# A change to a kernel

A Trainium2 kernel in raw Bass. Each change is traced through the code before it is run; then its result is given, and at the end why.

## The inputs

From the reference program:

~~~python
D_MODEL = 1024
BATCH = 1
SEQ = 512
DEPTH = 2
N_MEM = 256
HEAD_DIM = 64
MIX_WIDTH = 3 * D_MODEL // 4
MIX_HEADS = MIX_WIDTH // HEAD_DIM
MEM_HEADS = 4
MEM_WIDTH = MEM_HEADS * HEAD_DIM
NSA_KV_GROUPS = 4
NSA_GROUP_SIZE = MIX_HEADS // NSA_KV_GROUPS
KV_WIDTH = NSA_KV_GROUPS * HEAD_DIM
CMP_BLOCK = 32
CMP_STRIDE = 16
CMP_HIDDEN = 2 * HEAD_DIM
SEL_BLOCK = 64
SEL_TOPN = 16
WINDOW = 512
NSA_Q_BLOCK = 64
FORCE_SCORE = 1.0e4
NSA_IN = MIX_WIDTH + 6 * KV_WIDTH + 3 * MIX_HEADS + MEM_WIDTH
DECAY_LORA = 64
ICLR_LORA = 64
GATE_LORA = 160
RW_SHIFT = 3 * MIX_WIDTH + DECAY_LORA + ICLR_LORA + GATE_LORA
RW_IN = RW_SHIFT + MEM_WIDTH
GN_EPS = 64e-5
FFN_HIDDEN = -(-8 * D_MODEL // (3 * 256)) * 256
N_NSA = (DEPTH + 1) // 2
N_RWKV = DEPTH // 2
RMS_EPS = 1e-6
NEG_INF = -1e30
DEPTH_2 = 1
MEM_LEN = 256
D_MIX = D_MODEL
SSD_DIM = D_MIX // 2
SSD_HEAD_DIM = 64
SSD_HEADS = SSD_DIM // SSD_HEAD_DIM
SSD_GROUPS = 2
SSD_STATE = 64
CONV_K = 4
CHUNK = 128
SB_HEAD_DIM = 64
def setup_inputs(seed=0):
    out = dict(first_inputs(seed))
    for name, value in second_inputs(seed + 1).items():
        if name != "x":
            out[name + "_2"] = value
    return out
def setup_inputs(seed=0):
    import zlib
    import numpy as np
    out = dict(_drawn_inputs(seed))
    spreads = {}
    factors = {'norm_mem': 7.57,
     'rw_w2': 8.0,
     'rw_k_k': 2.924,
     'rw_lnx_b': 5.107,
     'norm_mix_g_2': 2.809,
     'conv_b_2': 4.397,
     'ssd_norm_g_2': 6.049,
     'sb_norm_g_2': 5.12,
     'norm_xa_g_2': 8.0,
     'norm_mem_g_2': 8.0,
     'norm_ff_g_2': 10.319,
     'final_g_2': 8.081}
    for name, (base, spread) in spreads.items():
        noise = np.random.default_rng([zlib.crc32(name.encode()), seed]).standard_normal(out[name].shape)
        drawn = base * np.exp(spread * noise) if base else spread * noise
        out[name] = __import__('jax').numpy.asarray(drawn.astype(out[name].dtype))
    for name, factor in factors.items():
        out[name] = (out[name] * factor).astype(out[name].dtype)
    return out
~~~

## The kernel

This version passes the check below. Parts that the changes do not touch are left out, as marked.

~~~python
import math
from contextlib import ExitStack
import numpy as np
import concourse.bass as bass
from concourse import mybir
F32 = mybir.dt.float32
F16 = mybir.dt.float16
BF16 = mybir.dt.bfloat16
ALU = mybir.AluOpType
ACT = mybir.ActivationFunctionType
AX = mybir.AxisListType
P = 128
D = 1024
KC = D // P
S = 512
TT = S // P
# ... lines 17 to 43 left out
AHEAD = 2
FF_SCALE = 1.0 / 8
HS = 1.0 / 16
# ... lines 47 to 49 left out
NBANK = 4
# ... lines 51 to 64 left out
class Tile:
    def __init__(self, n, eng, order):
        self.n, self.bank, self.eng, self.order = n, n % NBANK, eng, order
        self.split = None
def block_stack(nc, a, out, upto=None):
    ctx = ExitStack()
    with ctx:
# ... lines 72 to 75 left out
        xT = sb("xT", [P, KC, S])
# ... lines 77 to 83 left out
        ntmp = sb("ntmp", [P, 2, S])
        ident = sb("ident", [P, P])
# ... lines 86 to 101 left out
        cols = sb("cols", [P, 320])
# ... lines 103 to 116 left out
        bank = [banks[:, i, :] for i in range(8)]
# ... lines 118 to 127 left out
        acc_full = sem("acc_full")
# ... lines 129 to 134 left out
        cols_ready = sem("cols_ready")
# ... lines 136 to 160 left out
        d_sq = sem("d_sq")
        d_sum = sem("d_sum")
# ... lines 163 to 247 left out
        def tile(eng):
            t = Tile(len(tiles), eng, order[eng])
            order[eng] += 1
            tiles.append(t)
            return t
# ... lines 253 to 271 left out
        def until_tile(p, t):
            p["read" if "m" in p else "until"] = (acc_full, t.n + 1)
            if "m" in p:
                t.split = p["m"]
        vec = {}
        vec_dmas = []
        nrow = [0]
        def vrow(name, src, n):
            vec[name] = nrow[0]
# ... lines 281 to 289 left out
        for nm in ("final_norm", "final_g_2"):
# ... lines 291 to 314 left out
        def col(name, j, p0=0, p1=P):
            return cols[p0:p1, vec[name] + j:vec[name] + j + 1]
        MUC = lambda j: cols[:, (vec["rw_mu"] + j if j < 20 else MU20):(vec["rw_mu"] + j if j < 20 else MU20) + 1]
# ... lines 318 to 323 left out
        x_tiles = [tile("va"[k % 2]) for k in range(KC // 2)]
        vec_tile = tile("v")
        x_tiles += [tile("va"[k % 2]) for k in range(KC // 2)]
        for p in x_panels:
            until_tile(p, x_tiles[-1])
        dcount = dict(j=0, p=0, b=0, sq=0, add=0)
        def deferred(src, dst, gain, accs, n=S, k=KC, eps_col=0, rows=None, colr=None, gains=None):
            dn = dict(bias=eps[:, eps_col:eps_col + 1],
                      src=src, dst=dst, gain=gain, accs=accs, n=n, k=k, eps=eps_col, rows=rows, colr=colr, gains=gains,
                      sem=d_lo, c=dcount["b"], q0=dcount["sq"], a0=dcount["add"], r=dcount["j"], p=dcount["p"])
# ... lines 334 to 341 left out
        def feature_tile(w, c, width, h, eng, n=S, k=KC, m=P):
            t = tile(eng)
# ... lines 344 to 348 left out
        def token_tile(w, c, width, h, tts, eng, k=KC):
            t = tile(eng)
            v = bank[t.bank][:, 0:len(tts) * width].rearrange("p (t w) -> p t w", t=len(tts))
            mm = [(v[:, i, :], [(h[b_][:, kk, tt * P:tt * P + P], w[a_][:, kk, c:c + width], w, kk) for kk in range(k)
                                for b_, a_ in ((0, "hi"), (0, "lo"), (1, "hi"))])
                  for i, tt in enumerate(tts)]
# ... lines 355 to 357 left out
        acc_a, acc_b = blk(52)[:, 0, :], blk(53)[:, 0, :]
# ... lines 359 to 364 left out
        n1a = deferred(xT, hT, ("norm1", 0), [acc_a], rows=rsb[:, :], colr=rcol[:, 0:TT])
# ... lines 366 to 385 left out
        mem_tiles = [tile("va"[k % 2]) for k in range(KC // 2)]
# ... lines 387 to 393 left out
        cmp_hid = [tile("v") for _ in range(2)]
# ... lines 395 to 411 left out
        cmp_res = [tile("v") for _ in range(2)]
        nsa_q, nsa_rest = nsa_jobs, []
# ... lines 414 to 421 left out
        for c0, v_ in ((MIX + 3 * KV, vs), (MIX + 5 * KV, vw)):
            w = columns(wn, c0, KV)
            for i in range(2):
                t, mm, v = token_tile(w, 0, KV, hT, range(2 * i, 2 * i + 2), "va"[i % 2])
                nsa_rest.append((t, mm, v_[:, 2 * i:2 * i + 2, :], v, range(2 * i, 2 * i + 2)))
        nsa_jobs = nsa_q + nsa_rest
# ... lines 428 to 459 left out
        for c in range(6):
            ob = bank[6 + c % 2]
            heads = [6 * (c // 3) + c % 3, 6 * (c // 3) + 3 + c % 3]
            for i in QORDER:
                for kind, (kT_, v_) in enumerate(((ksT, vs), (kwT, vw))):
# ... lines 465 to 467 left out
                    group((20, 22, 24, 6), (40, 42, 48), N=N, gates=[gates[:, i, g0 + 3 * w:g0 + 3 * w + 1] for w in range(2)],
                          first=([(ob[s_, :], vcb[:, h // R1, :], PTc[0:NCMP, h, :]) for h, s_ in zip(heads, sides)]
                                 if i == QORDER[0] and kind == 0 else None),
                          units=[dict(q=[x[s_, c, i * P:i * P + P] for x in qT], k=[x[s_, c // 3, 0:N] for x in kT_], D=dd,
                                      o=ob[s_, i * P:i * P + P], start=False, slope=slopes[h],
                                      v=[v_[:, t, h // R1 * HD:h // R1 * HD + HD] for t in range(i + 1)])
                                 for h, s_ in zip(heads, sides)],
# ... lines 475 to 497 left out
        def residual_half(w_dram, h, k, hf):
            ts = [tile("v") for _ in range(4)]
# ... lines 500 to 521 left out
        def swiglu(l):
            nm = deferred(xT, hF, ("norm2", l * KC), [acc_a], rows=rsb[:, :])
# ... lines 524 to 536 left out
        n1b = deferred(xT, hT, ("norm1", KC), [acc_a], rows=rsb[:, :])
        ffn[0].append(n1b)
        tzr = ntmp
# ... lines 540 to 550 left out
        rp_tiles = [{} for _ in range(JP)]
# ... lines 552 to 611 left out
        EARLY = NBANK
# ... lines 613 to 632 left out
        mem2_tiles = [tile("va"[k % 2]) for k in range(KC // 2)]
# ... lines 634 to 643 left out
        for b in range(2):
            w = columns(a["w_xv_2"][0], b * M, M)
            t, mm, v = token_tile(w, 0, M, mn2, range(2), "va"[b % 2])
            mem2_jobs.append((t, mm, vx[:, :, b * M:b * M + M], v, range(2)))
        ffn[1][2].append(residual_half(a["w_ffn_out"][1], hid, FT, 1))
        n1f = deferred(xT, hT, ("norm_mix_g_2", 0), [acc_a, acc_b], rows=r1row, colr=rcol[:, 0:TT], gains=("final_norm", 0))
# ... lines 650 to 666 left out
        for c0, dst, sc in ((1288, q2, HD ** -0.5), (1800, k2, 1.0)):
            if dst is k2:
                xd_tiles = [tile("v") for _ in range(4)]
                bt_tile = tile("a")
                ac_tile = tile("v")
                gram_tiles = [tile("va"[i]) for i in range(2)]
# ... lines 673 to 677 left out
        for b in range(2):
            w = columns(wi2, 2312 + b * M, M)
            for i in range(2):
                t, mm, v = token_tile(w, 0, M, hT, range(2 * i, 2 * i + 2), "va"[i % 2])
# ... lines 682 to 702 left out
        n2b = deferred(xT, hF, ("norm_xa_g_2", 0), [acc_a], eps_col=1, rows=rsb[:, :])
# ... lines 704 to 721 left out
        n2c = deferred(xT, hF, ("norm_ff_g_2", 0), [acc_a], eps_col=1, rows=rsb[:, :])
        ff1_jobs = []
        for b in range(16):
            w = columns(a["w_ff1_2"][0], b * M, M)
            for c in range(2):
                t, mm, v = feature_tile(w, c * P, P, hF, "v")
                ff1_jobs.append((t, mm, 2 * b + c, v))
        ff2_halves = [residual_half(a["w_ff2_2"][0], hid, FFT, hf) for hf in range(2)]
# ... lines 730 to 736 stand in the diff
                for w, k0, kk in ps:
                    if w is ps[-1][0]:
                        until_tile(w, ts[-1])
                    else:
                        nread += 1
                        w["read"] = (panel_read, nread)
        def read_out(eng, ts):
            for e, s_ in (("v", evac_v), ("a", evac_a)):
                n = [t.order for t in ts if t.eng == e]
                if n:
                    eng.wait_ge(s_, max(n) + 1)
        def done(t):
            return evac_v if t.eng == "v" else evac_a
        def splits_until(m, now):
            while m >= len(splits):
                m -= 1
            while m > now and splits[m]["n"] - NSLOT > splits[now]["n"]:
                m -= 1
            return m
        def chained(eng, s_):
            n = [0]
            def link(ins):
                n[0] += 1
                ins.then_inc(s_, 1)
                eng.wait_ge(s_, n[0])
# ... lines 762 to 766 left out
        RC_A = Steps(rc_a, "tokb", "tokk", "tokv", *[f"y{l}{h}" for l in range(1, 6) for h in range(2)])
        RS_T = Steps(rs_t, "x", "u", "y", "s")
        RS_V = Steps(rs_v, "x", "y", "s")
        jobs_of = lambda jobs: [j[0] for j in jobs]
        block = ctx.enter_context(nc.Block())
        @block.sync
        def _(sp):
            for p in panels:
                if p["n"] >= NSLOT:
# ... lines 776 to 782 stand in the diff
            o = out.rearrange("z (t p) d -> p (z t) d", p=P)
            for tt in range(TT):
                read_out(sp, [t for t, tt_, _ in out_tiles if tt_ == tt])
                sp.dma_start(o[:, tt, :], out_sb[:, tt, :]).then_inc(out_sent, 16)
            sp.wait_ge(out_sent, 16 * TT)
        @block.gpsimd
        def _(pool):
            link = chained(pool, chain_p)
            ms = nc.gpsimd.memset
# ... lines 792 to 796 left out
            link(ms(ident[:], 0.0))
            link(aff(out=ident[:], in_=ident[:], compare_op=ALU.not_equal, fill=1.0, base=0, pattern=[[-1, P]],
# ... lines 799 to 803 left out
            link(ms(nones[:], -1.0))
            for i, e in enumerate((EPS1, EPS2, EPS_GN, 1.0, 1e-24)):
                link(ms(eps[:, i:i + 1], e))
            for gp in range(2):
                for r in range(3):
                    for gg in range(2):
                        h = 3 * (2 * gp + gg) + r
                        x = 6 * gg + 3 * gp + r
# ... lines 812 to 820 stand in the diff
                            pool.wait_ge(d_sum, u)
                        nc.gpsimd.tensor_tensor(acc, acc, ntmp[:, u % 2, 0:dn["n"]], ALU.add).then_inc(d_sum, 1)
                        u += 1
            sums(n1a)
            sums(mem_norm[0])
            link(ms(zeros[:], 0.0))
            link(ms(blockones[:], 0.0))
            for hf in range(2):
# ... lines 829 to 869 left out
            sums(ffn[0][0])
            sums(n1b)
# ... lines 872 to 890 left out
            link(nc.gpsimd.tensor_copy(ident16, ident[:]))
# ... lines 892 to 894 left out
            sums(ffn[1][0])
            sums(mem2_norm)
            sums(n1f)
            read_out(pool, xd_tiles)
# ... lines 899 to 919 left out
            pool.wait_ge(sf_y, TT)
            for k in range(4):
                nc.gpsimd.tensor_tensor(yS[:, k, :], yS[:, k, :], zT[:, k, :], ALU.mult).then_inc(ssd_gated, 1)
            pool.wait_ge(ssd_gated, 4)
            pool.wait_ge(ssd_root, 1)
            for k in range(4):
                nc.gpsimd.tensor_tensor(zT[:, k, :], yS[:, k, :], rsb[:, :], ALU.mult).then_inc(ssd_scaled, 1)
            sums(nsb)
# ... lines 928 to 934 stand in the diff
            seen = set()
            def opened(t):
                if t.n >= NBANK:
                    read_out(pe, [tiles[t.n - NBANK]])
            def arrived(w):
                if w["n"] not in seen:
                    seen.add(w["n"])
                    if "m" in w:
# ... lines 943 to 945 left out
            def products(t, sums, nm=None):
                opened(t)
                for v, prods in sums:
# ... lines 949 to 956 left out
                last.then_inc(acc_full, 1)
            def turned(t, views):
                opened(t)
                for v, src in views:
                    last = nc.tensor.transpose(v, src, ident[0:src.shape[0], 0:src.shape[0]])
                last.then_inc(acc_full, 1)
            def row_sums(dn):
                pe.wait_ge(d_sum, dn["a0"] + (dn["k"] - 1) * len(dn["accs"]))
                for i, acc in enumerate(dn["accs"]):
                    if dn["rows"] is not None:
                        last = mm(bank[(4, 6)[i]][:, 0:dn["n"]], ones[:], acc, start=True, stop=True)
                    if dn["colr"] is not None:
                        for tt in range(dn["n"] // P):
                            c = 8 * i + tt
                            last = mm(bank[5][:, c:c + 1], acc[:, tt * P:tt * P + P], ones[:, 0:1], start=True, stop=True)
                last.then_inc(d_part, 1)
            def gemm(jobs, nm=None, sums=None, at=0, then={}):
                for n, j in enumerate(jobs):
                    products(j[0], j[1], nm)
                    if n == at and sums is not None:
                        row_sums(sums)
                    if n in then:
                        then[n]()
            def split_sum(halves, h0):
                for hf, ts, ps, h in halves:
                    if hf == 1 and halves is ffn[1][2]:
                        gemm(mem2_jobs, mem2_norm, mem2_norm)
                    for t in ts:
                        opened(t)
                    for w, k0, kk in ps:
# ... lines 987 to 989 left out
                        for c, t in enumerate(ts):
# ... lines 991 to 994 left out
                            if w is ps[-1][0]:
                                last.then_inc(acc_full, 1)
# ... lines 997 to 1007 left out
            def attention(name):
# ... lines 1009 to 1015 left out
                def turn(g):
# ... lines 1017 to 1023 left out
                    for w in range(2):
                        for t in range(g["N"] // P):
                            last = nc.tensor.transpose(bank[4 + w][:, t * P:t * P + P], g["P"][w][:, t * P:t * P + P], ident[:])
# ... lines 1027 to 1054 left out
            pe.wait_ge(ident_ready, 1)
            arrived(x_panels[0])
            arrived(x_panels[1])
            for k, t in enumerate(x_tiles):
                if k == KC // 2:
                    pe.wait_ge(vec_in, 16 * len(vec_dmas))
                    vb = bank[vec_tile.bank]
                    turned(vec_tile, [(vb[:, 0:P], rows[:, 0, :]), (vb[:, P:2 * P], rows[:, 1, :]),
# ... lines 1063 to 1069 stand in the diff
                turned(t, [(bank[t.bank][:, (2 * kk + tt) * P:(2 * kk + tt) * P + P],
                            mem_panel["v"][:, tt, (2 * k + kk) * P:(2 * k + kk) * P + P]) for kk in range(2) for tt in range(2)])
            pe.wait_ge(cols_ready, 1)
            for j in range(2):
                w, t = cmp_panels[j], cmp_hid[j]
                opened(t)
                arrived(w)
                pe.wait_ge(cmp_pos, 2 * j + 2)
# ... lines 1078 to 1080 left out
                last.then_inc(acc_full, 1)
            gemm(mem_jobs[0], mem_norm[0], mem_norm[0])
            gemm(mem_jobs[1], mem_norm[1])
            for j in range(2):
                t = cmp_res[j]
                opened(t)
# ... lines 1087 to 1096 left out
                last.then_inc(acc_full, 1)
# ... lines 1098 to 1107 left out
            def cmp_turned(xs):
                pe.wait_ge(cmp_w, 1)
                for x in xs:
                    if x >= 4:
                        pe.wait_ge((cmp_pt, cmp_ptv)[x % 2], (x - 4) // 2 + 1)
                    for i in range(TT):
                        last = nc.tensor.transpose(bank[4 + x % 4][0:NCMP, i * P:i * P + P], CU[:, i * H1 + x, :], ident[:])
                    last.then_inc(cmp_t, 1)
            gemm([gate_job])
            gemm(nsa_rest, then={1: cmp_scores, 6: lambda: cmp_turned(cmp_turns[0]),
# ... lines 1118 to 1120 left out
            read_out(pe, jobs_of(nsa_jobs))
# ... lines 1122 to 1127 left out
            gemm(wo_jobs[0])
            def swiglu_pe(f):
                nm, jobs, halves, h0, then = f
                for g_, u_, j in jobs:
                    products(g_[0], g_[1], nm)
                    if j == 0:
                        row_sums(nm)
                    products(u_[0], u_[1])
                if f is ffn[1]:
                    arrived(mem2_panel)
                    for k, t in enumerate(mem2_tiles):
                        turned(t, [(bank[t.bank][:, (2 * kk + tt) * P:(2 * kk + tt) * P + P],
                                    mem2_panel["v"][:, tt, (2 * k + kk) * P:(2 * k + kk) * P + P])
                                   for kk in range(2) for tt in range(2)])
# ... lines 1142 to 1163 left out
            def mem_turn(g):
# ... lines 1165 to 1168 left out
                for w in range(2):
                    for t in range(2):
                        last = nc.tensor.transpose(bank[6][:, w * M + t * P:w * M + t * P + P], g["P"][w][:, t * P:t * P + P], ident[:])
# ... lines 1172 to 1206 left out
            gemm(rw_jobs, n1b, n1b, then={i: lambda i=i: rw_pieces(i) for i in range(len(rw_jobs))})
# ... lines 1208 to 1210 left out
            read_out(pe, [rp_tiles[-1]["b"]])
# ... lines 1212 to 1229 left out
            def tok(c, src, b_, turn=lambda hs: ident[hs, hs]):
# ... lines 1231 to 1235 left out
            def wo_mem(early):
                for t, v, prods in early:
                    opened(t)
# ... lines 1239 to 1317 left out
            for t, sums_, _, v in wo_jobs[1][0:EARLY]:
                for i, p in enumerate(sums_[0][1]):
                    last = mm(v, p[0], p[1], start=False, stop=(i == 3 * JP - 1), skip_group_check=True)
                last.then_inc(acc_full, 1)
            gemm(wo_jobs[1][EARLY:])
            swiglu_pe(ffn[1])
            gemm(z_jobs, n1f, n1f)
            gemm(conv_jobs)
            gemm([dt_job])
            def ssd_tokens():
                pe.wait_ge(conv_a, 12)
                for c, t in enumerate(xd_tiles):
                    turned(t, [(bank[t.bank][:, k * P:k * P + P], xbc[:, k, c * P:c * P + P]) for k in range(4)])
                turned(bt_tile, [(bank[bt_tile.bank][:, c * P:c * P + P], xbc[:, 4, c * P:c * P + P]) for c in range(4)])
                pe.wait_ge(sd_v, 1)
                opened(ac_tile)
                mm(bank[ac_tile.bank][:, 0:32], triu[:], small[:, 1, :], start=True, stop=True)
                mm(bank[ac_tile.bank][:, 32:64], ones[:], small[:, 1, :], start=True, stop=True).then_inc(acc_full, 1)
                for g, t in enumerate(gram_tiles):
                    opened(t)
# ... lines 1338 to 1340 left out
                    last.then_inc(acc_full, 1)
            gemm(qkv_jobs, then={3: ssd_tokens})
            read_out(pe, xd_tiles + [bt_tile, ac_tile])
            read_out(pe, jobs_of(qkv_jobs))
# ... lines 1345 to 1426 left out
            if n3 == 0:
                pe.wait_ge(sb_out, NP)
            gemm(wout_jobs[0], nssd, then={n3 - 1: lambda: pe.wait_ge(sb_out, NP)})
            gemm(wout_jobs[1], nsb, nsb)
            gemm(xq_jobs, n2b, n2b)
            read_out(pe, jobs_of(xq_jobs))
            attention("xa")
            pe.wait_ge(att_out, nout[0])
# ... lines 1435 to 1445 stand in the diff
            link = chained(act, chain_a)
            at = [0]
            def split_to(m):
                while at[0] <= m:
                    w = splits[at[0]]
                    act.wait_ge(landed[w["slot"]], w["level"])
                    if at[0] >= NSPLIT:
                        act.wait_ge(*splits[at[0] - NSPLIT]["read"])
                    A(w_hi[:, at[0] % NSPLIT, 0:w["size"]], wring[:, w["slot"], 0:w["size"]], ACT.Copy).then_inc(split_hi, 1)
                    at[0] += 1
            def tile_in(t):
                if t.split is not None:
                    split_to(splits_until(t.split + AHEAD, t.split))
                act.wait_ge(acc_full, t.n + 1)
            def copy_out(t, dst, v, scale=1.0):
                tile_in(t)
                A(dst, v, ACT.Copy if isinstance(scale, float) else ACT.Identity, scale=scale).then_inc(evac_a, 1)
# ... lines 1463 to 1469 stand in the diff
                    to = acc
                    if k:
                        u = nsquare[0]
                        nsquare[0] += 1
                        to = ntmp[:, u % 2, 0:dn["n"]]
                        if u >= 2:
                            act.wait_ge(d_sum, u - 1)
                    A(to, dn["src"][:, k, 0:dn["n"]], ACT.Square,
                      scale=col(dn["gains"][0], k) if i else 1.0).then_inc(d_sq, 1)
            def root(dn):
# ... lines 1480 to 1491 left out
                if dn in (n1a, mem_norm[0], mem2_norm):
                    link(last)
                    last = A(dn["colr"], dn["colr"], ACT.Copy, scale=1.0 / HS)
                return last
            def prepare(dn, ready):
                for k in range(dn["k"]):
                    ready(k)
                    high(dn, k)
                    square(dn, k)
            def added(jobs):
                def ready(k):
                    t = jobs[k][0]
                    split_to(splits_until(t.split + AHEAD, t.split))
                    act.wait_ge(evac_v, t.order + 1)
                return ready
            def added_split(halves):
                def ready(k):
                    if k % 4 == 0:
                        for w, _, _ in halves[k // 4][2]:
                            split_to(splits_until(w["m"] + AHEAD, w["m"]))
                    act.wait_ge(evac_v, halves[k // 4][1][k % 4].order + 1)
                return ready
            def by_token(t, dst, v, tts, c0=0):
                tile_in(t)
                for i, tt in enumerate(tts):
                    last = A(dst[:, i, :], v[:, i, :], ACT.Identity, scale=rcol[:, c0 + tt:c0 + tt + 1])
                last.then_inc(evac_a, 1)
            def plain(jobs, then={}, n0=0):
                nlist = n0
                for i, (t, _, dst, v, sc) in enumerate(jobs):
                    split_to(splits_until(t.split + AHEAD, t.split))
# ... lines 1523 to 1526 left out
                    elif t.eng == "a":
# ... lines 1528 to 1554 left out
                    if i < g1:
                        probs(groups[i])
                    if g0 <= i - TO_TURN < g1:
                        copy(groups[i - TO_TURN])
                    if i - TO_VALUES >= g0:
                        output(groups[i - TO_VALUES])
            def exp_ln():
                nc.scalar.preload_act_table_set("natural_log_exp_and_others")
            act.wait_ge(rows_clear, 1)
# ... lines 1564 to 1579 stand in the diff
                split_to(splits_until(t.split + AHEAD, t.split))
            for k, t in enumerate(mem_tiles):
                if t.eng == "a":
                    copy_out(t, memT[:, 2 * k:2 * k + 2, :], bank[t.bank][:].rearrange("p (k m) -> p k m", k=2))
            prepare(mem_norm[0], lambda k: read_out(act, [mem_tiles[k // 2]]))
            prepare(mem_norm[1], lambda k: None)
            split_to(mem_jobs[0][0][0].split)
            for j in range(2):
# ... lines 1588 to 1590 left out
            split_to(splits_until(m + AHEAD, m))
# ... lines 1592 to 1605 left out
            split_to(splits_until(m + AHEAD, m))
            plain(nsa_rest, {0: gates_exp, 3: cmp_exp,
                             6: lambda: cmp_copies(cmp_turns[0]), 7: lambda: cmp_copies(cmp_turns[1]),
                             8: lambda: cmp_copies(cmp_turns[2])}, len(nsa_q))
# ... lines 1610 to 1612 left out
            split_to(splits_until(m + AHEAD, m))
# ... lines 1614 to 1618 left out
            def swiglu_act(f, jw):
# ... lines 1620 to 1622 left out
                for g_, u_, j in jobs:
                    t = g_[0]
                    split_to(splits_until(t.split + AHEAD, t.split))
# ... lines 1626 to 1631 left out
                if f is ffn[1]:
                    for k, t in enumerate(mem2_tiles):
                        if t.eng == "a":
                            copy_out(t, memT2[:, 2 * k:2 * k + 2, :], bank[t.bank][:].rearrange("p (k m) -> p k m", k=2))
                    prepare(mem2_norm, lambda k: read_out(act, [mem2_tiles[k // 2]]))
                ready = added_split(halves)
                for k in range(KC):
                    if k == 4 and f is ffn[1]:
                        m = mem2_jobs[0][0].split
                        split_to(splits_until(m + AHEAD, m))
                        root(mem2_norm).then_inc(d_root, 1)
                        act.wait_ge(d_root, mem2_norm["r"] + 1)
                        for t, _, dst, v, tts in mem2_jobs:
                            split_to(splits_until(t.split + AHEAD, t.split))
                            if t.eng == "a":
                                by_token(t, dst, v, tts, 8)
                    ready(k)
                    high(then, k)
                    square(then, k)
# ... lines 1651 to 1656 left out
            split_to(splits_until(m + AHEAD, m))
# ... lines 1658 to 1675 left out
            def lora(j):
# ... lines 1677 to 1680 left out
                copy_out(t["g"], gT[:, j, :], bank[t["g"].bank][:])
# ... lines 1682 to 1734 left out
            for i, (t, _, dst, v, j, m) in enumerate(rw_jobs):
                split_to(splits_until(t.split + AHEAD, t.split))
# ... lines 1737 to 1759 left out
            for c in range(NCH + 1):
                if c == 2:
                    m = wo_jobs[1][0][0].split
                    split_to(splits_until(m + AHEAD, m))
# ... lines 1764 to 1797 left out
            split_to(splits_until(m + AHEAD, m))
# ... lines 1799 to 1806 left out
            for n, (t, _, dst, v) in enumerate(z_jobs):
                split_to(splits_until(t.split + AHEAD, t.split))
                act.wait_ge(evac_v, t.order + 1)
                A(dst, tz2[:, n % 2, :], ACT.Silu).then_inc(silued, 1)
            for n, (t, _, dst, v, c) in enumerate(conv_jobs):
                split_to(splits_until(t.split + AHEAD, t.split))
# ... lines 1813 to 1824 left out
            def ssd_tokens():
                copy_out(bt_tile, Btok, bank[bt_tile.bank][:])
                copy_out(gram_tiles[1], GR[1], bank[gram_tiles[1].bank][:])
# ... lines 1828 to 1852 left out
            for u in range(4 * NP):
# ... lines 1854 to 1857 left out
                if u in (3, 5, 7):
                    split_to(splits_until(m0 + (u - 3) // 2, m0))
# ... lines 1860 to 1867 left out
                if u in (10, 14):
# ... lines 1869 to 1872 left out
                    high(nsb, k)
                    square(nsb, k)
# ... lines 1875 to 1885 left out
            high(nsb, 2)
            square(nsb, 2)
            act.wait_ge(sb_out, NP)
            high(nsb, 3)
            square(nsb, 3)
            for t, _, _, _ in wout_jobs[0]:
                split_to(splits_until(t.split + AHEAD, t.split))
# ... lines 1893 to 1897 left out
            split_to(splits_until(m + AHEAD, m))
# ... lines 1899 to 1901 left out
            for n, (t, _, j, v) in enumerate(ff1_jobs):
                split_to(splits_until(t.split + AHEAD, t.split))
                hidden(2 * FT + n)
            prepare(n2f, added_split(ff2_halves))
            root(n2f).then_inc(d_root, 1)
            act.wait_ge(d_root, n2f["r"] + 1)
            for t, tt, kh in out_tiles:
                if t.eng == "a":
                    tile_in(t)
                    A(out_sb[:, tt, kh * 512:kh * 512 + 512], bank[t.bank][:], ACT.Identity,
                      scale=rcol[:, tt:tt + 1]).then_inc(evac_a, 1)
        @block.vector
        def _(dve):
# ... lines 1915 to 1917 left out
            def split_to(m):
                while at[0] <= m:
                    w = splits[at[0]]
                    sl = at[0] % NSPLIT
                    dve.wait_ge(split_hi, at[0] + 1)
                    V.tensor_tensor(w_lo[:, sl, 0:w["size"]], wring[:, w["slot"], 0:w["size"]], w_hi[:, sl, 0:w["size"]],
                                    ALU.subtract).then_inc(split_lo, 1)
                    at[0] += 1
            def tile_in(t):
                if t.split is not None:
                    split_to(splits_until(t.split + AHEAD, t.split))
                dve.wait_ge(acc_full, t.n + 1)
            def copy_out(t, dst, v, scale=1.0):
                tile_in(t)
                if isinstance(scale, float) and scale == 1.0:
                    V.tensor_copy(dst, v).then_inc(evac_v, 1)
                else:
                    V.tensor_scalar(dst, v, scale, None, ALU.mult).then_inc(evac_v, 1)
            def low(dn, k):
                n = dn["n"]
                dve.wait_ge(d_hi, dn["c"] + k + 1)
                V.scalar_tensor_tensor(dn["dst"][1][:, k, 0:n], dn["src"][:, k, 0:n], dgain(dn, k), dn["dst"][0][:, k, 0:n],
                                       ALU.mult, ALU.subtract).then_inc(d_lo, 1)
            def by_token(t, dst, v, tts, c0=0):
                tile_in(t)
                for i, tt in enumerate(tts):
                    last = V.tensor_scalar(dst[:, i, :], v[:, i, :], rcol[:, c0 + tt:c0 + tt + 1], None, ALU.mult)
                last.then_inc(evac_v, 1)
            def plain(jobs, rows=rsb[:, :], c0=0, then={}, n0=0):
                back = None
                for i, (t, _, dst, v, sc) in enumerate(jobs):
                    split_to(splits_until(t.split + AHEAD, t.split))
                    if isinstance(dst, list):
# ... lines 1951 to 1954 left out
                        V.scalar_tensor_tensor(tzs[:, n % 2, :], v, 1.0 / HS, rows, ALU.mult, ALU.mult).then_inc(evac_v, 1)
# ... lines 1956 to 1958 left out
                    elif t.eng == "v":
# ... lines 1960 to 1962 left out
                        else:
                            V.scalar_tensor_tensor(dst, v, (sc or 1.0) / HS, rows, ALU.mult, ALU.mult).then_inc(evac_v, 1)
# ... lines 1965 to 1974 left out
            def add_residual(jobs, dn):
                for t, _, k, v in jobs:
                    tile_in(t)
                    V.tensor_tensor(xT[:, k, :], xT[:, k, :], v, ALU.add).then_inc(evac_v, 1)
                    if k:
                        low(dn, k - 1)
                low(dn, KC - 1)
            def add_half(half, dn, scale=1.0):
                hf, ts, ps, h = half
                for w, _, _ in ps:
                    split_to(splits_until(w["m"] + AHEAD, w["m"]))
                for c, t in enumerate(ts):
                    tile_in(t)
                    x_ = xT[:, 4 * hf + c, :]
                    V.scalar_tensor_tensor(x_, bank[t.bank][:], scale, x_, ALU.mult, ALU.add).then_inc(evac_v, 1)
                    if c and dn is not None:
                        low(dn, 4 * hf + c - 1)
                if dn is not None:
                    low(dn, 4 * hf + 3)
# ... lines 1994 to 1997 left out
            def attention(name):
# ... lines 1999 to 2028 left out
                        b_, c = g["evac"]
                        V.tensor_tensor(h_lo[:, c, :], b_[:], h_hi[:, c, :], ALU.subtract).then_inc(att_out, 1)
                for i in range(g0, g1 + TO_VALUES):
                    if i < g1:
                        shape(groups[i])
                    if g0 <= i - 1 < g1:
                        weigh(groups[i - 1])
                    if g0 <= i - TO_TURN < g1:
# ... lines 2037 to 2053 stand in the diff
            for hf in range(2):
                V.tensor_copy(dskip[hf * HD:hf * HD + HD, :], bcast[hf * HD:hf * HD + HD, 52 + hf:60:2])
            V.tensor_scalar(ncols[:, 0:12], cols[:, vec["rw_w0"]:vec["rw_w0"] + 12], -1.0, None, ALU.mult)
# ... lines 2057 to 2066 stand in the diff
                p0 = POS + n // 2 * CS
                last = None
                for hf in range(2):
                    s_, nb = slice(hf * HD, hf * HD + HD), S // CS - hf
                    per = dst[s_, 2 * c:2 * c + 2, 0:nb * CS].rearrange("p g (b l) -> p g b l", l=CS)
                    last = V.tensor_tensor(per, per, cols[s_, p0:p0 + CS].unsqueeze(1).unsqueeze(1).broadcast_to([HD, 2, nb, CS]),
                                           ALU.add)
                last.then_inc(cmp_pos, 1)
            dve.wait_ge(d_root, n1a["r"] + 1)
            plain(nsa_q)
            for n, (t, _, dst, v, c) in enumerate(cmp_jobs):
                split_to(splits_until(t.split + AHEAD, t.split))
                tile_in(t)
                for g in range(2):
                    gs = slice(g * HD, g * HD + HD)
                    V.scalar_tensor_tensor(dst[0:HD, 2 * c + g, :], v[gs, :], 1.0 / HS, rsb[gs, :], ALU.mult, ALU.mult)
                    last = V.scalar_tensor_tensor(dst[HD:P, 2 * c + g, 0:S - CS], v[gs, CS:S], 1.0 / HS, rsb[gs, CS:S],
# ... lines 2084 to 2086 left out
            for k, t in enumerate(mem_tiles):
                if t.eng == "v":
                    copy_out(t, memT[:, 2 * k:2 * k + 2, :], bank[t.bank][:].rearrange("p (k m) -> p k m", k=2))
            for l in range(2):
                for k in range(KC):
                    low(mem_norm[l], k)
            split_to(mem_jobs[0][0][0].split)
# ... lines 2094 to 2111 left out
            copy_out(cmp_res[0], kcb[:], bank[cmp_res[0].bank][:, 0:2 * NCMP].rearrange("p (c n) -> p c n", c=2))
# ... lines 2113 to 2115 left out
            copy_out(cmp_res[1], vcb[:], bank[cmp_res[1].bank][0:NCMP, 0:KV].rearrange("p (g d) -> p g d", g=G1))
            c48 = lambda i: cst[:, i, :]
            bc = lambda i: c48(i).unsqueeze(2).broadcast_to([P, 48, NCMP])
            def gates_in():
                t, _, v = gate_job
# ... lines 2121 to 2158 left out
            plain(nsa_rest, then={1: cmp_peaks, 2: cmp_shifted, 4: cmp_weights,
                                  6: lambda: cmp_copies(cmp_turns[0]), 7: lambda: cmp_copies(cmp_turns[1]),
                                  8: lambda: cmp_copies(cmp_turns[2])}, n0=len(nsa_q))
# ... lines 2162 to 2164 left out
            split_to(splits_until(m + AHEAD, m))
            attention("nsa")
            add_residual(wo_jobs[0], ffn[0][0])
            def swiglu_dve(f):
                nm, jobs, halves, h0, then = f
                for g_, u_, j in jobs:
# ... lines 2171 to 2175 left out
                    V.scalar_tensor_tensor(hraw[0][:, j % 2, :], g_[2], 1.0 / HS, rsb[:, :], ALU.mult, ALU.mult).then_inc(evac_v, 1)
# ... lines 2177 to 2179 left out
                    V.scalar_tensor_tensor(hraw[1][:, j % 2, :], u_[2], 1.0 / HS, rsb[:, :], ALU.mult, ALU.mult).then_inc(evac_v, 1)
# ... lines 2181 to 2184 left out
                if f is ffn[1]:
                    for k, t in enumerate(mem2_tiles):
                        if t.eng == "v":
                            copy_out(t, memT2[:, 2 * k:2 * k + 2, :], bank[t.bank][:].rearrange("p (k m) -> p k m", k=2))
                    for k in range(KC):
                        low(mem2_norm, k)
                add_half(halves[0], then)
                if f is ffn[1]:
                    m = mem2_jobs[0][0].split
                    split_to(splits_until(m + AHEAD, m))
# ... lines 2195 to 2203 left out
            def mix_shifted(n):
                _, _, dst, _, j, m = shift_jobs[n]
# ... lines 2206 to 2220 left out
                V.tensor_scalar(g["P"][0], g["P"][0], st[:, 3, 0:1], None, ALU.mult).then_inc(att_weight, 1)
# ... lines 2222 to 2278 left out
            for i, (t, _, dst, v, j, m) in enumerate(rw_jobs):
# ... lines 2280 to 2283 left out
                if j is None:
                    V.scalar_tensor_tensor(dst, v, m / HS, rsb[:, :], ALU.mult, ALU.mult).then_inc(evac_v, 1)
                else:
                    if n >= 2:
                        dve.wait_ge(mixed, n - 1)
                    V.scalar_tensor_tensor(tzr[0:m, n % 2, :], v, 1.0 / HS, rsb[0:m, :], ALU.mult, ALU.mult).then_inc(evac_v, 1)
# ... lines 2290 to 2325 left out
            read_out(dve, [x["b"] for x in rp_tiles] + [x["g"] for x in rp_tiles])
            for c in range(NCH + 1):
# ... lines 2328 to 2332 left out
                if c == 2:
                    m = wo_jobs[1][0][0].split
                    split_to(splits_until(m + AHEAD, m))
# ... lines 2336 to 2393 left out
            split_to(splits_until(m + AHEAD, m))
# ... lines 2395 to 2399 left out
            for k in range(4):
                V.scalar_tensor_tensor(xT[:, k, :], xT[:, k, :], col("final_norm", k), r1row, ALU.mult, ALU.mult)
            dve.wait_ge(nf_root, 2)
            V.tensor_tensor(rsb[:, :], r1row, acc_b, ALU.mult)
            V.scalar_tensor_tensor(rcol[:, 0:TT], rcol[:, 0:TT], 1.0 / HS, rcol[:, 4:8], ALU.mult, ALU.mult).then_inc(nf_done, 1)
# ... lines 2405 to 2416 left out
            for n, (t, _, dst, v) in enumerate(z_jobs):
# ... lines 2418 to 2420 left out
                V.scalar_tensor_tensor(tz2[:, n % 2, :], v, 1.0 / HS, rsb[:, :], ALU.mult, ALU.mult).then_inc(evac_v, 1)
                V.scalar_tensor_tensor(xT[:, 4 + n, :], xT[:, 4 + n, :], col("final_norm", 4 + n), r1row, ALU.mult, ALU.mult)
            for n, (t, _, dst, v, c) in enumerate(conv_jobs):
# ... lines 2424 to 2428 left out
                V.scalar_tensor_tensor(tz2[:, n % 2, :], v, 1.0 / HS, rsb[:, :], ALU.mult, ALU.mult).then_inc(evac_v, 1)
# ... lines 2430 to 2432 left out
            t, _, v = dt_job
# ... lines 2434 to 2450 left out
            def ssd_tokens():
# ... lines 2452 to 2462 left out
                copy_out(gram_tiles[0], GR[0], bank[gram_tiles[0].bank][:])
# ... lines 2464 to 2471 left out
            def ssd_m(H):
                c, g = divmod(H, 2)
                dve.wait_ge(sc_e, H + 1)
                if H == 0:
                    read_out(dve, gram_tiles)
# ... lines 2477 to 2507 left out
            for u in range(4 * NP):
# ... lines 2509 to 2525 left out
                if u in (4, 6, 8):
                    split_to(splits_until(m0 + (u - 4) // 2, m0))
                if u in (11, 15):
                    low(nsb, (u - 11) // 4)
# ... lines 2530 to 2535 left out
            low(nsb, 2)
            low(nsb, 3)
            if upto == "sb":
                return
            for t, _, k, v in wout_jobs[0]:
                tile_in(t)
                V.tensor_tensor(xT[:, k, :], xT[:, k, :], v, ALU.add).then_inc(evac_v, 1)
            dve.wait_ge(d_root, nsb["r"] + 1)
            for n, (t, _, k, v) in enumerate(wout_jobs[1]):
# ... lines 2545 to 2547 left out
                link(V.scalar_tensor_tensor(tzo[:, n % 2, :], v, 1.0 / HS, rsb[:, :], ALU.mult, ALU.mult))
                V.tensor_tensor(xT[:, k, :], xT[:, k, :], tzo[:, n % 2, :], ALU.add).then_inc(evac_v, 1)
                if k:
                    low(n2b, k - 1)
            low(n2b, KC - 1)
            m = xq_jobs[0][0].split
            split_to(splits_until(m + AHEAD, m))
# ... lines 2555 to 2557 left out
            split_to(splits_until(m + AHEAD, m))
            attention("xa")
            add_residual(wxo_jobs, n2c)
            for n, (t, _, j, v) in enumerate(ff1_jobs):
# ... lines 2562 to 2564 left out
                if j >= 2:
                    dve.wait_ge(hid_lo, 2 * FT + j - 1)
                V.scalar_tensor_tensor(hraw[0][:, j % 2, :], v, FF_SCALE / HS, rsb[:, :], ALU.mult, ALU.mult).then_inc(evac_v, 1)
                if j:
                    hidden(2 * FT + j - 1)
                dve.wait_ge(evac_v, t.order + 1)
                V.scalar_tensor_tensor(hraw[1][:, j % 2, :], hraw[0][:, j % 2, :], 0.0, hraw[0][:, j % 2, :], ALU.max,
                                       ALU.mult).then_inc(hid_f32, 1)
# ... lines 2573 to 2578 stand in the diff
                    tile_in(t)
                    V.tensor_scalar(out_sb[:, tt, kh * 512:kh * 512 + 512], bank[t.bank][:], rcol[:, tt:tt + 1], None,
                                    ALU.mult).then_inc(evac_v, 1)
_OUT = (1, S, D)
def kernel(**inputs):
    import concourse.bacc as bacc
    from concourse.bass_utils import run_bass_kernel_spmd
    nc = bacc.Bacc("TRN2", target_bir_lowering=False, num_devices=1)
    arrays, args = {}, {}
# ... lines 2588 to 2595 left out
~~~

## The check

Each version is built for the chip and then run in the instruction-level simulator with its race detector on. The run must end, and the outputs must be finite and agree with the reference within bounds. A version can fail by a data race, a semaphore race, a deadlock, NaN or inf, wrong values, a read of memory that it has not written, or a refusal by the build. The simulator fills memory that was never written with NaN and refuses most reads of bytes that still belong to an earlier tile.

## Change 1, to the kernel above

~~~diff
--- before.py
+++ after.py
@@ -730,7 +730,9 @@
         yT = blk(36, 8)
         n2f = deferred(xT, (yT,), ("final_g_2", 0), [acc_a], eps_col=1, colr=rcol[:, 0:TT])
         out_sb = blk(0, 4, D)
-        out_tiles = [(tile("va"[i % 2]), i % TT, i // TT) for i in range(2 * TT)]
+        out_tiles = [(tile("va"[i // TT]), i % TT, i // TT) for i in range(2 * TT)]
+        for (t, _, _), b in zip(out_tiles[TT:], (4, 6, 7, out_tiles[0][0].bank)):
+            t.bank = b
         nread = 0
         for halves in (ffn[0][2], ffn[1][2], ff2_halves):
             for hf, ts, ps, h in halves:
@@ -776,7 +778,7 @@
                     sp.wait_ge(*panels[p["n"] - NSLOT]["until"])
                 for dst, src in p["parts"]:
                     sp.dma_start(dst, src).then_inc(landed[p["slot"]], 16)
-                if p["n"] == 2:
+                if p["n"] == 1:
                     sp.wait_ge(rows_clear, 1)
                     for dst, src in vec_dmas[1::2]:
                         sp.dma_start(dst, src).then_inc(vec_in, 16)
@@ -812,9 +814,9 @@
                         link(ms(cslope[:, x:x + 1], slopes[h]))
                         link(ms(qscale[gg * HD:gg * HD + HD, gp * 3 + r:gp * 3 + r + 1], HD ** -0.5 / slopes[h]))
             pool.nop().then_inc(consts, 1)
-            def sums(dn):
+            def sums(dn, kn=None):
                 u = dn["a0"]
-                for k in range(1, dn["k"]):
+                for k in range(1, kn or dn["k"]):
                     for i, acc in enumerate(dn["accs"]):
                         pool.wait_ge(d_sq, dn["q0"] + k * len(dn["accs"]) + i + 1)
                         if u:
@@ -928,7 +930,7 @@
             sums(n2b)
             attention("xa")
             sums(n2c)
-            sums(n2f)
+            sums(n2f, KC - 1)
         @block.tensor
         def _(pe):
             mm = nc.tensor.matmul
@@ -1063,7 +1065,7 @@
                                       (vb[:, POS:POS + 2 * CS], rows[0:2 * CS, 2, :])])
                 turned(t, [(bank[t.bank][:, tt * P:tt * P + P], x_panels[tt // 2]["v"][:, tt % 2, k * P:k * P + P]) for tt in range(TT)])
             pe.wait_ge(consts, 1)
-            gemm(nsa_q, n1a, n1a, 1)
+            gemm(nsa_q, n1a, n1a, NBANK - 1)
             gemm(cmp_jobs)
             arrived(mem_panel)
             for k, t in enumerate(mem_tiles):
@@ -1435,11 +1437,19 @@
             gemm(wxo_jobs)
             gemm(ff1_jobs, n2c, n2c)
             split_sum(ff2_halves, 2 * FT)
-            for n, (t, tt, kh) in enumerate(out_tiles):
+            def turned_out(t, tt, kh):
                 pe.wait_ge(d_hi, n2f["c"] + 4 * kh + 4)
-                if n == TT:
-                    row_sums(n2f)
-                turned(t, [(bank[t.bank][:, k * P:k * P + P], yT[:, kh * 4 + k, tt * P:tt * P + P]) for k in range(4)])
+                for k in range(4):
+                    last = nc.tensor.transpose(bank[t.bank][:, k * P:k * P + P], yT[:, kh * 4 + k, tt * P:tt * P + P], ident[:])
+                last.then_inc(acc_full, 1)
+            for t, tt, kh in out_tiles[0:TT]:
+                opened(t)
+                turned_out(t, tt, kh)
+            for t, tt, kh in out_tiles[TT:-1]:
+                turned_out(t, tt, kh)
+            row_sums(n2f)
+            read_out(pe, [out_tiles[0][0]])
+            turned_out(*out_tiles[-1])
         @block.scalar
         def _(act):
             A = nc.scalar.activation
@@ -1463,7 +1473,7 @@
             nsquare = [0]
             def high(dn, k):
                 if k == 0 and dn is n1a:
-                    act.wait_ge(cols_ready, 1)
+                    read_out(act, [vec_tile])
                 A(dn["dst"][0][:, k, 0:dn["n"]], dn["src"][:, k, 0:dn["n"]], ACT.Identity, scale=dgain(dn, k)).then_inc(d_hi, 1)
             def square(dn, k):
                 for i, acc in enumerate(dn["accs"]):
@@ -1564,16 +1574,30 @@
             for dst, src in vec_dmas[0::2]:
                 act.dma_start(dst, src).then_inc(vec_in, 16)
             exp_ln()
-            for k, t in enumerate(x_tiles):
-                if t.eng == "a":
-                    copy_out(t, xT[:, k, :], bank[t.bank][:])
+            def taken(k):
+                copy_out(x_tiles[k], xT[:, k, :], bank[x_tiles[k].bank][:])
+            def scaled(k):
+                read_out(act, [x_tiles[k]])
+                high(n1a, k)
+            taken(1)
+            taken(3)
+            scaled(0)
+            scaled(1)
+            taken(5)
             split_to(0)
-            for k, t in enumerate(x_tiles):
-                read_out(act, [t])
-                high(n1a, k)
+            scaled(2)
+            scaled(3)
+            taken(7)
+            for k in range(4, KC):
+                scaled(k)
+            split_to(1)
+            for k in range(4):
+                square(n1a, k)
             split_to(splits_until(AHEAD, 0))
-            for k in range(KC):
+            for k in range(4, KC):
                 square(n1a, k)
+            act.wait_ge(cols_ready, 1)
+            split_to(NBANK - 1)
             root(n1a).then_inc(d_root, 1)
             plain(nsa_q)
             for t, _, _, _, _ in cmp_jobs:
@@ -2037,17 +2061,23 @@
                         copy(groups[i - TO_TURN])
                     if i - TO_VALUES >= g0:
                         output(groups[i - TO_VALUES])
-            for k, t in enumerate(x_tiles[0:KC // 2]):
-                if t.eng == "v":
-                    copy_out(t, xT[:, k, :], bank[t.bank][:])
+            def taken(k):
+                copy_out(x_tiles[k], xT[:, k, :], bank[x_tiles[k].bank][:])
+            taken(0)
+            taken(2)
             tile_in(vec_tile)
             link(V.tensor_copy(cols[:, 0:POS + 2 * CS], bank[vec_tile.bank][:, 0:POS + 2 * CS]))
+            link(V.tensor_scalar(cols[:, 0:vec["final_norm"]], cols[:, 0:vec["final_norm"]], HS, None, ALU.mult))
             dve.nop().then_inc(evac_v, 1)
-            for k, t in enumerate(x_tiles):
-                if k >= KC // 2 and t.eng == "v":
-                    copy_out(t, xT[:, k, :], bank[t.bank][:])
+            taken(4)
+            low(n1a, 0)
+            low(n1a, 1)
+            taken(6)
+            split_to(0)
+            for k in range(2, KC):
+                low(n1a, k)
+            split_to(splits_until(AHEAD, 0))
             nf, nx, nb = (vec[n] for n in ("final_norm", "norm_mix_g_2", "sb_norm_g_2"))
-            V.tensor_scalar(cols[:, 0:nf], cols[:, 0:nf], HS, None, ALU.mult)
             V.tensor_scalar(cols[:, nx:nx + 4 * KC], cols[:, nx:nx + 4 * KC], HS, None, ALU.mult)
             link(V.tensor_scalar(cols[:, nb:nb + 4], cols[:, nb:nb + 4], HS, None, ALU.mult))
             V.tensor_tensor(cols[:, nx:nx + KC], cols[:, nx:nx + KC], cols[:, nf:nf + KC], ALU.mult)
@@ -2057,10 +2087,7 @@
             V.tensor_scalar(omu[:, 0:20], cols[:, vec["rw_mu"]:vec["rw_mu"] + 20], -1.0, 1.0, ALU.mult, ALU.add)
             V.tensor_scalar(omu[:, 20:21], MUC(20), -1.0, 1.0, ALU.mult, ALU.add).then_inc(cols_ready, 1)
             dve.wait_ge(cols_ready, 1)
-            split_to(0)
-            for k in range(KC):
-                low(n1a, k)
-            split_to(splits_until(AHEAD, 0))
+            split_to(NBANK - 1)
             def placed(n):
                 t, _, dst, v, c = cmp_jobs[n]
                 dve.wait_ge(evac_v, t.order + 1)
@@ -2573,6 +2600,10 @@
             hidden(2 * FT + FFT - 1)
             add_half(ff2_halves[0], None, FF_SCALE ** -2)
             add_half(ff2_halves[1], None, FF_SCALE ** -2)
+            u = n2f["a0"] + KC - 2
+            dve.wait_ge(d_sq, n2f["q0"] + KC)
+            dve.wait_ge(d_sum, u)
+            V.tensor_tensor(acc_a, acc_a, ntmp[:, u % 2, :], ALU.add).then_inc(d_sum, 1)
             dve.wait_ge(d_root, n2f["r"] + 1)
             for t, tt, kh in out_tiles:
                 if t.eng == "v":
~~~

### Trace

1. Hunks in order.
 - `out_tiles`: first four now engine "v" (kh 0), last four "a" (kh 1); the last four get banks 4, 6, 7 and the first out tile's bank.
 - SP: half of the vector DMAs move from after panel 2 to after panel 1 (`vec_in`, `rows_clear`).
 - Pool: `sums(dn, kn)`; `sums(n2f, KC - 1)` leaves out the last add (`d_sum`, `acc_a`, `ntmp`).
 - PE: n1a `row_sums` moves from after job 1 to after job 3; the output transposes are rearranged, with `row_sums(n2f)` after seven tiles.
 - ACT: `high` waits for `vec_tile` rather than `cols_ready`; the start is interleaved; `cols_ready` and `split_to(3)` now stand before `root(n1a)`.
 - DVE: same interleave, HS scaling of `cols[:, 0:nf]` moved before the vec nop, `low(n1a)` moved up, `split_to(3)` after `cols_ready`; at the end it makes n2f's last add itself.

2. Start-up tile numbers. x0..x3 are n=0..3, vec is n=4, x4..x7 are n=5..8. Banks: 0,1,2,3 / 0 / 1,2,3,0. The v orders are x0=0, x2=1, vec=2, x4=3, x6=4; the a orders are x1=0, x3=1, x5=2, x7=3. DVE still evacuates 0, 2, vec, 4, 6 and ACT 1, 3, 5, 7, so `evac_v` and `evac_a` counts keep their meaning.

3. Does the interleave deadlock? ACT: `taken(1)` needs `acc_full`≥2, `taken(3)` ≥4. `scaled(0)` needs `evac_v`≥1, then ≥3 in `high`. DVE reaches 3 after `acc_full`≥5; PE's vec tile needs only `evac_v`≥1 and `vec_in`. DVE's `low(n1a, 1)` needs `d_hi`≥2, given by `scaled(1)`, whose own wait is `evac_a`≥1. `taken(5)` needs `acc_full`≥7: PE's n=5 needs `evac_a`≥1 and n=6 needs `evac_v`≥2, both there. `taken(7)` needs `acc_full`≥9: n=7 needs `evac_a`≥2, n=8 needs `evac_v`≥3. `scaled(6)` needs `evac_v`≥5, from DVE's `taken(6)`, which stands after `low(n1a,1)`, already fed. DVE's `split_to(0)` needs `split_hi`≥1, given before ACT's `scaled(2)`. No cycle.

4. Is the gain ready when `high(n1a, 0)` reads it? The copy into `cols` and the HS multiply are each passed through `link`, which waits on the chain semaphore after each. Only then comes `dve.nop().then_inc(evac_v, 1)`. The Trainium skill's PSUM page warns that a nop's increment does not signal completion of earlier engine work; here the chain wait stands in front, so the increment follows the write. The range `0:vec["final_norm"]` is the same as before and is scaled once, since the old line is removed. The later writes start at nx and nb; the wait for `cols_ready` formerly covered them, but n1a's gain "norm1" sits in the part scaled by the early multiply, as the old `0:nf` line shows. The exact body of `dgain` is left out.

5. `low(n1a, k)` reads `xT[:, k]`, `cols` and hT hi. `d_hi`≥k+1 follows ACT's `high(k)`, itself behind `read_out(act, [x_tiles[k]])`, so even the DVE's own copy of an even k has completed. `square` k=0..7 reads xT after all highs. First trip writes `acc_a`; k=1 has u=0, k=2 u=1, k=3 u=2 waiting `d_sum`≥1; Pool's `sums(n1a)` supplies it. Order holds.

6. Moved `cols_ready` wait: can ACT block before DVE signals? DVE must first finish `split_to(splits_until(AHEAD, 0))`, at most split 2, needing `split_hi`≥3. ACT runs the same call before its `cols_ready` wait. Closed.

7. `gemm(nsa_q, n1a, n1a, 3)`: tiles n=9..12 open on x4..x7, all evacuated without root. Job index 4 would be n=13 and need tile 9 read, which needs root; `row_sums` after index 3 lies just before that. The four tiles need weight splits before root: with at most one new panel per tile these are splits 0..3, the reason for `split_to(NBANK - 1)` on ACT and DVE. Could split 3 wait on a reused slot? NSPLIT and NSLOT are left out. With the AHEAD of 2 beside the current split, three slots at least are implied, so the earliest release needed is split 0's read. Its tiles come among the first of PE's jobs, with hi, lo, `d_hi` and `d_lo` already produced and no need of root. Panel 1's ring slot is released by `x_tiles[-1]`. The printed lines show no cycle.

8. SP at panel 1: `rows_clear` comes from Pool's start with no dependence on SP. Panels 0 and 1 feed PE either way; panel 2 merely lands later. PE's `vec_in` total is unchanged.

9. Output, last add. For k=7, ACT's `nsquare` index is a0+6, as is the DVE's `u = n2f["a0"] + KC - 2`; both use `ntmp[:, u % 2]`. Pool runs k=1..6, bringing `d_sum` to a0+6. DVE waits `d_sq`≥q0+8 (the eighth square) and `d_sum`≥a0+6, then raises it to a0+7, which `row_sums` awaits. Two engines now increment `d_sum`: is that a semaphore race? DVE's increment is behind every Pool increment, and no Pool add follows, so each value has one source. The add is a legal SBUF tensor_tensor with both inputs [128, 512] from partition 0. ACT's last square needs only `d_sum`≥a0+5.

10. Banks of the output. Tiles 0..3 call `opened`, waiting for the four tiles of ff2 half 1, evacuated by DVE in `add_half`. Tiles 4..6 write banks 4, 6, 7 without `opened`. Last users? The xa attention ended behind `pe.wait_ge(att_out, nout[0])`. Then `row_sums(n2c)` wrote bank 4 (`rows` set, one acc). ACT's root reads it, and the 32 ff1 tiles cannot recycle four banks until DVE has evacuated with the resulting `rsb`; PE's waits on those evacuations order the root's read before the new write. n2f has rows None and `colr`, so its `row_sums` uses bank 5 only and spares tiles sitting in 4, 6 and 7.

11. Last tile reuses the first out tile's bank. `read_out(pe, [out_tiles[0][0]])` waits for DVE's evacuation, which awaits `d_root`, which awaits `row_sums(n2f)`; PE issued that earlier. No cycle. PE's transposes keep the n order, so `acc_full`≥t.n+1 still names the right tile, tile seven included. ACT meanwhile reads 4, 6, 7, DVE reads 0..3: distinct banks at each moment.

12. SP's `read_out` per tt takes one "v" and one "a" tile and waits on both. `out_sb` is written only after `d_root`, as before. `yT` is guarded by `d_hi` c+4 for kh 0 and c+8 for kh 1, waited inside `turned_out`.

13. Forecast: no fault is visible. The riskiest access is the unguarded write to bank 4 by the fifth output tile, closed by the `opened` waits of the later ff1 tiles, which stand behind n2c's root. The residual doubt is the slot depth behind `split_to(NBANK - 1)` in left-out constants. The version is expected to pass.

Verdict before the run: it passes the check (chance of passing: 84 in 100).

### Result

The version passed the check. It also gave the right result on a Trainium2 chip.

## Why change 1 passed

A near version deadlocked:

~~~text
DeadlockException: Deadlock detected!
simulate(): machine quiescent with 46 timeline(s) still parked — deadlock:
  core 0 I-1406: parked on SemWait { wait: SyncWait { sync_type: semaphore, id: 113, ant_name: Some("split_lo"), wait_mode: sem_ge_imm, wait_value: Some(4), wait_reg: None }, receive_overhead_ns: 29 }
  core 0 I-1423: parked on DeviceA
~~~

From that version to this one:

~~~diff
--- before.py
+++ after.py
@@ -1598,4 +1598,5 @@
                 square(n1a, k)
             act.wait_ge(cols_ready, 1)
+            split_to(NBANK - 1)
             root(n1a).then_inc(d_root, 1)
             plain(nsa_q)
@@ -2087,4 +2088,5 @@
             V.tensor_scalar(omu[:, 20:21], MUC(20), -1.0, 1.0, ALU.mult, ALU.add).then_inc(cols_ready, 1)
             dve.wait_ge(cols_ready, 1)
+            split_to(NBANK - 1)
             def placed(n):
                 t, _, dst, v, c = cmp_jobs[n]
~~~

The weakest place is the pause before the first `root`. `gemm(nsa_q, n1a, n1a, NBANK - 1)` now puts `row_sums(n1a)` after four jobs, with `NBANK = 4`. Root cannot be computed without those sums, so everything the four jobs consume must be made by ACT and DVE before they stop for root.

Their banks are free: tiles 9 to 12 follow x4..x7, evacuated without root. The weight splits are tighter. `splits_until(AHEAD, 0)` with `AHEAD = 2` returns at most 2, giving splits 0 to 2, so `split_lo` stops at 3. Later splits come from `plain(nsa_q)`, after root on ACT and after the `d_root` wait on DVE.

`split_to(NBANK - 1)` in both streams makes split 3 and brings `split_lo` to 4. The near version lacks exactly these two lines, and its I-1406 is parked on `split_lo` with `wait_value: Some(4)`: likely PE before the fourth job, while ACT and DVE likely wait for root, which needs the sums behind that job. The engine and the other parked waits are not printed.

The rule comes from the code and is confirmed by the message: no producer may stop for a result whose production still needs its next output. Before the change, sums came after job index 1, needing at most splits 0 and 1 if each job takes one new panel.

The trace in hindsight. Step 7 decided it: it gave the four splits needed before root as "the reason for `split_to(NBANK - 1)` on ACT and DVE", which the near run's wait for 4 bears out. Its bound of three split slots, and the claim that split 0 can be released early, rested on left-out `NSPLIT` and `NSLOT`; the pass settles that split 3 finds a slot. Step 8 rested on left-out lines for `rows_clear`, step 4 for `dgain`, and step 10 for the attention reads of banks 4, 6 and 7; the passing run raised no fault there. Step 13 ranked the bank 4 write as riskiest, which no printed run tests by removal.

To carry over. When a reduction that gates other engines is moved behind more matmul jobs, count every split, slot and bank those jobs consume, and check that each producer makes that many before its own wait on the reduction's result.
